# A change to a kernel

A Trainium2 kernel in raw Bass. Each change is traced through the code before it is run; then its result is given, and at the end why.

## The inputs

From the reference program:

~~~python
D_MODEL = 1024
BATCH = 1
SEQ = 512
DEPTH = 2
GRID_W = 64
CTX_LEN = 256
BRANCH_W = D_MODEL // 2
N_BRANCH = 3
M_HEADS = 4
M_DV = BRANCH_W // M_HEADS
M_DQK = M_DV // 2
M_CHUNK = 128
M_INIT = -1e30
POOL_GROUPS = 4
POOL_GC = BRANCH_W // POOL_GROUPS
POOL_WINDOWS = (2, 4, 8, 16)
NA_HEADS = 8
NA_DH = BRANCH_W // NA_HEADS
NA_KH = 8
NA_KW = 16
N_EXPERTS = 16
EXPERT_FF = D_MODEL
EC_FACTOR = 2
ROPE_BASE = 10000.0
RMS_EPS = 1e-6
N_MOD = 6
SPLIT_SIZES = (M_HEADS * M_DQK, M_HEADS * M_DQK, M_HEADS * M_DV, M_HEADS * M_DV, 4 * M_HEADS,
               POOL_GROUPS * POOL_GC, NA_HEADS * NA_DH, NA_HEADS * NA_DH, NA_HEADS * NA_DH,
               N_BRANCH * D_MODEL)
PROJ_W = sum(SPLIT_SIZES)
kernel_name = 'hybrid_mlstm_pool_natten_ecmoe_dit'
_drawn_inputs = setup_inputs
def setup_inputs(seed: int = 0) -> dict:
    key = jax.random.key(seed)
    ks = jax.random.split(key, 20)
    f32 = jnp.float32
    def nrm(k, shape, scale):
        return jax.random.normal(k, shape, f32) * scale
    D = D_MODEL
    lin = jnp.linspace(3.0, 6.0, M_HEADS, dtype=f32)
    gb_base = jnp.zeros((4, M_HEADS), f32).at[1].set(lin).at[3].set(lin)
    return {
        'x': nrm(ks[0], (BATCH, SEQ, D), 1.0),
        'c': nrm(ks[1], (BATCH, D), 1.0),
        'ctx': nrm(ks[2], (BATCH, CTX_LEN, D), 1.0),
        'c_ctx': nrm(ks[3], (D,), 1.0),
        'norm_gain': 1.0 + nrm(ks[4], (DEPTH, 4, D), 0.05),
        'ada_w': nrm(ks[5], (DEPTH, D, N_MOD * D), 0.5 * D ** -0.5),
        'ada_b': nrm(ks[6], (DEPTH, N_MOD * D), 0.02),
        'w_in': nrm(ks[7], (DEPTH, D, PROJ_W), D ** -0.5),
        'mlstm_gate_bias': gb_base[None] + nrm(ks[8], (DEPTH, 4, M_HEADS), 0.1),
        'pool_w': nrm(ks[9], (DEPTH, POOL_GROUPS, POOL_GC, POOL_GC), POOL_GC ** -0.5),
        'pool_scale': 1.0 + nrm(ks[10], (DEPTH, BRANCH_W), 0.1),
        'na_rpb': nrm(ks[11], (DEPTH, NA_HEADS, 2 * NA_KH - 1, 2 * NA_KW - 1), 0.1),
        'w_branch': nrm(ks[12], (DEPTH, N_BRANCH, BRANCH_W, D), BRANCH_W ** -0.5),
        'w_out': nrm(ks[13], (DEPTH, D, D), D ** -0.5),
        'router_w': nrm(ks[14], (DEPTH, D, N_EXPERTS), D ** -0.5),
        'w_gate': nrm(ks[15], (DEPTH, N_EXPERTS, D, EXPERT_FF), D ** -0.5),
        'w_up': nrm(ks[16], (DEPTH, N_EXPERTS, D, EXPERT_FF), D ** -0.5),
        'w_down': nrm(ks[17], (DEPTH, N_EXPERTS, EXPERT_FF, D), EXPERT_FF ** -0.5),
    }
def setup_inputs(seed=0):
    import zlib
    import numpy as np
    out = dict(_drawn_inputs(seed))
    spreads = {}
    factors = {'na_rpb': 3.789}
    for name, (base, spread) in spreads.items():
        noise = np.random.default_rng([zlib.crc32(name.encode()), seed]).standard_normal(out[name].shape)
        drawn = base * np.exp(spread * noise) if base else spread * noise
        out[name] = __import__('jax').numpy.asarray(drawn.astype(out[name].dtype))
    for name, factor in factors.items():
        out[name] = (out[name] * factor).astype(out[name].dtype)
    return out
~~~

## The kernel

This version passes the check below. Parts that the changes do not touch are left out, as marked.

~~~python
import concourse.bass as bass
from concourse import mybir
from contextlib import ExitStack
F32 = mybir.dt.float32
F32R = mybir.dt.float32r
U32 = mybir.dt.uint32
ALU = mybir.AluOpType
ACT = mybir.ActivationFunctionType
AX = mybir.AxisListType
D, S, CTX, DEPTH = 1024, 512, 256, 2
TOK = S + CTX
P = 128
KD = D // P
LT, CT = S // P, CTX // P
NT = LT + CT
BW = D // 2
KB = BW // P
MH, DV, DK = 4, 128, 64
# ... lines 19 to 30 left out
CI, CU, CL, CMF, CMB, CNM, CED, CCOS, CSIN, CSEL = 0, 128, 256, 384, 512, 640, 768, 832, 1088, 1344
# ... lines 32 to 53 left out
    half = DK // 2
# ... lines 55 to 64 left out
def build(nc, A, out):
    ctx = ExitStack()
    with ctx:
        def sb(name, width, dt=F32, parts=P):
            return ctx.enter_context(nc.sbuf_tensor(name, [parts, width], dt))
        made = {}
        def sem(name):
            if name not in made:
                made[name] = ctx.enter_context(nc.semaphore(name))
            return made[name]
# ... lines 75 to 87 left out
        hi_r = rounded("hi_r", NT * D, zone_at).rearrange("p (k t) -> p k t", k=KD)
        lo_r = rounded("lo_r", NT * D, x_at).rearrange("p (k t) -> p k t", k=KD)
# ... lines 90 to 100 left out
        def cut(area, off, pattern=None, width=None, parts=P, **k):
# ... lines 102 to 119 left out
        ident = cst[:, CI:CI + P]
# ... lines 121 to 133 left out
        cA = [sm(16, "p (k s) -> p k s", k=KD) for _ in range(2)]
        cG = [sm(16, "p (k s) -> p k s", k=KD) for _ in range(2)]
        def cS(l, i):
            return modc[l][:, 24 * i:24 * i + 8, :]
# ... lines 138 to 161 left out
        part = cut(zone, 28976, None, TOK)
# ... lines 163 to 201 left out
        pin = cut(zone, o, "p (g t) -> p g t", 4 * TOK, g=4); o += 4 * TOK
# ... lines 203 to 213 left out
        xn = cut(zone, 12288, "p (t d) -> p t d", 6144, t=NT)
        junk = cut(zone, 24600, None, 1024)
        affT = cut(zone, 24740, None, S, parts=128)
# ... lines 217 to 239 left out
        oh = cut(zone, 23296, None, S)
        iota = cut(zone, 28976, None, S)
# ... lines 242 to 245 left out
        PS = [ctx.enter_context(nc.psum_tensor(f"ps{i}", [P, 1024], F32)) for i in range(4)]
        def bank(j):
            return PS[j // 2][:, (j % 2) * 512:(j % 2) * 512 + 512]
        v_dram = [dram(f"v_dram{l}", (S, BW)) for l in range(DEPTH)]
        xn_dram = [dram(f"xn_dram{l}", (TOK, D)) for l in range(DEPTH)]
        x_dram = [dram(f"x_dram{l}", (S, D)) for l in range(DEPTH)]
        moe_dram = [dram("moe_lat", (S, D)), dram("moe_ctx", (CTX, D))]
# ... lines 253 to 256 left out
        def add(key, src, slot, pat, **k):
            filled[slot] += 1
            units[key] = (src, slot, filled[slot], pat, k)
# ... lines 260 to 262 left out
        ORDER = ((("ada", 0), 0), (("ada", 1), 1), (("ada", 2), 2), (("ada", 3), 3), (("qk", 0), 1), (("qk", 1), 2), (("v", 0), 0),
# ... lines 264 to 270 left out
        for l in range(DEPTH):
            def nxt(key, src, slot):
                add((l,) + key, src, slot, None)
            def half_cols(name, half):
                c = dict(qk=C_QK, v=C_V, o=C_O, kn=C_KN, qn=C_QN, vn=C_VN, pu=C_PU)[name]
                return w_in[l][512 * half:512 * half + 512, c:c + 512].rearrange("(k p) n -> p k n", p=P)
            for key, slot in ORDER:
                if key[0] == "ada":
                    nxt(("ada", l, key[1]), kn512(ada[l], 512 * key[1]), slot)
                else:
                    nxt(key, half_cols(*key), slot)
# ... lines 282 to 289 left out
        SPLITS = [(name, half) for name in ("qk", "v", "o", "kn", "qn", "vn", "pu") for half in HALVES.get(name, (0, 1))] \
            + [(name, q) for q in range(12) for name in ("bg", "wb")]
        NSP = len(SPLITS)
        PER = dict(half=7, h_hi=8, x_back=80, hss=1, hroot=1, m_nd=12, m_qcs=12, logit=6, wa_hi=7, wa_lo=7, x_new=6, x_T=6, xT_a=6, xT_d=6, xst=6, rstx=6, route=6, lg4=6, n3_ss=6, x_tile=6, xn_out=48, pu=4, pw_in=16, rope=4,
# ... lines 294 to 302 left out
        def n1_dve(l, what, n):
            return 18 * l + {"rstd": n + n // 2 + 1, "xn": n + n // 2 + 2, "scale": 10, "low": 11 + n}[what]
# ... lines 305 to 307 left out
        def nt(l):
            return NT if l == 0 else LT
        def TW(l):
            return P * nt(l)
        def streams(l):
            return [(0, 0, S)] + ([(1, S, CTX)] if l == 0 else [])
        def br_hi(b):
            return br_up[:, b] if b < 2 else br_lo[:, 0]
        def both():
            return [(0, 0, S), (1, S, CTX)]
# ... lines 318 to 327 left out
        def end_pe(l, name):
            return len(END_PE) * l + END_PE.index(name) + 1
        def end_dve(l, name):
            return len(END_DVE) * l + END_DVE.index(name) + 1
        def end_act(l, name):
            return len(END_ACT) * l + END_ACT.index(name) + 1
        def gate_pe(l, name):
# ... lines 335 to 340 stand in the diff
        def scan_outputs(l):
            return [(r, (FW, BWD)[r][st]) for st in range(6) for r in range(2) if (FW, BWD)[r][st] < nt(l)]
        def att_steps(l):
            st = [("L", hg, b, 2 * hg + i) for hg in range(2) for b in range(NB) for i in range(2)]
            if l == 0:
                st += [("C", hg, b, 2 * hg + i) for hg in range(2) for b in range(CT) for i in range(2)]
            return st
# ... lines 348 to 351 left out
        def _(pe):
            mm, tr = nc.tensor.matmul, nc.tensor.transpose
            def unit(key):
                src, slot, count, _, _ = units[key]
                pe.wait_ge(w_ready(slot), 16 * count)
                return slot_ap(slot)
            def k8(w):
                return w.rearrange("p (k n) -> p k n", k=KD)
            def split_unit(l, *key):
                pe.wait_ge(sem("w_lo"), l * NSP + SPLITS.index(key) + 1)
                s = units[(l,) + key][1]
                return [x(s, ring_r).rearrange("p (k n) -> p k n", k=4) for x in (unit_hi, unit_lo)]
            def rows3(dst, k, kk, t, w, start, stop, n0=0):
                for n, (a, b) in enumerate(((hi_r, w[0]), (hi_r, w[1]), (lo_r, w[0]))):
                    i = mm(dst[:, n0:512], a[:, k, t * P:(t + 1) * P], b[:, kk, n0:512], start=start and n == 0,
                           stop=stop and n == 2)
                return i
            def cols3(dst, k, kk, f, t0, tw, w, start, stop):
                for n, (a, b) in enumerate(((hi_r, w[0]), (hi_r, w[1]), (lo_r, w[0]))):
# ... lines 371 to 382 left out
            def ada_columns(l, g, b):
                pe.wait_ge(sem("ada_rows"), 3 * l + g + 1)
                for j in range(4):
                    i = tr(bank(b)[:, j * P:(j + 1) * P], modr[g][:, j, :], ident)
# ... lines 387 to 389 left out
            for l in range(DEPTH):
                first = l == 0
                if first:
                    pe.wait_ge(sem("stage_in"), 80 * DEPTH)
                    for j in range(DEPTH):
                        i = tr(bank(0)[:, j * P:j * P + NP_ROWS], stage[j][0:NP_ROWS, :], ident[0:NP_ROWS, 0:NP_ROWS])
                    i.then_inc(sem("stage_T"), 1)
                    pe.wait_ge(sem("csil"), 1)
                def early_columns(tiles=range(NT)):
                    for t in tiles:
                        if t % 2:
                            pe.wait_ge(sem("n1_dve"), n1_dve(l, "xn", t))
                        else:
                            pe.wait_ge(sem("n1_xn"), l * 3 + t // 2 + 1)
                        for k in range(3):
                            i = tr(PS[k][:, t * P:(t + 1) * P], xn[:, t, k * P:(k + 1) * P], ident)
                            if t == NT - 1:
                                i.then_inc(sem("n1_T"), 1)
                for j in range(4):
                    if first and j == 2:
                        early_columns()
                    if not first and j == 3:
                        early_columns(range(2))
                    ada_unit(l, j, 6)
# ... lines 414 to 427 stand in the diff
                        q = k % 4
                        for _, t0, tw in both():
                            i = mm(PS[3][32 * q:32 * q + 32, t0:t0 + tw], gw[:, k, :], src[:, k, t0:t0 + tw].bitcast(F32),
                                   start=(n < 4), stop=(n >= 12), skip_group_check=True)
                    i.then_inc(sem("narrow"), 1)
                b7 = bank(7)
                def select_gates():
# ... lines 435 to 446 left out
                def gate_rows():
                    pe.wait_ge(sem("gate_dve"), gate_dve(l, "ga"))
                    tr(b7[0:64, 192:320], ga.rearrange("p r c -> p (r c)"), ident).then_inc(sem("gate_pe"), 1)
                def maxima_back():
                    pe.wait_ge(sem("gate_dve"), gate_dve(l, "cm"))
                    mm(b7[:, 320:384], amx[0:64, 0:1].to_broadcast([64, P]), ident[0:64, 0:64], start=True, stop=True)
                    tr(b7[:, 384:448], cm, ident[0:64, 0:64]).then_inc(sem("gate_pe"), 1)
                def u_rows():
                    pe.wait_ge(sem("gate_dve"), gate_dve(l, "gexp"))
                    tr(b7[0:64, 192:320], ucol.rearrange("p r c -> p (r c)"), ident).then_inc(sem("gate_pe"), 1)
                def qk_turn(j):
# ... lines 458 to 462 left out
                    if j == 1:
                        pe.wait_ge(sem("gate_dve"), gate_dve(l, "uS"))
                    if j >= 2:
                        pe.wait_ge(sem("qkT"), l * PER["qkT"] + j - 1)
                    for x in range(0 if c < nt(l) else 2, 4):
                        i = tr(bank((5, 7)[j % 2])[:, x * P:(x + 1) * P], qk_tm[:, c, x * P:(x + 1) * P], ident)
                    i.then_inc(sem("qk_tr"), 1)
# ... lines 470 to 482 stand in the diff
                            for k in range(4):
                                i = rows3(bank(banks[t]), 4 * half + k, k, t, w, half == 0 and k == 0, half == 1 and k == 3,
                                          0 if u or t < nt(l) else 256)
                            if half:
                                i.then_inc(sem("proj"), 1)
                            elif t == NT - 1:
                                i.then_inc(sem("half"), 1)
                            if slot == 6:
                                select_gates()
                            if slot == 9:
                                gate_sums()
                            if slot == 10:
                                gate_rows()
                            if slot == 12:
                                maxima_back()
                            if slot == 14:
                                u_rows()
                            if 16 <= slot < 22:
                                qk_turn(slot - 16)
# ... lines 502 to 528 left out
                steps_out = [n for n in range(12) if (FW, BWD)[n % 2][n // 2] < nt(l)]
# ... lines 530 to 562 left out
                def head_cols(t):
# ... lines 564 to 566 left out
                    for j in range(KB):
                        i = tr(bank(4 + t % 2)[:, j * P:(j + 1) * P], hfin[t % 2][:, j * P:(j + 1) * P], ident)
                    i.then_inc(sem("mtr"), 1)
                for half in range(2):
                    w = split_unit(l, "o", half)
                    for t in range(nt(l)):
# ... lines 573 to 580 left out
                        for k in range(4):
                            i = rows3(bank(O_BANKS[t]), 4 * half + k, k, t, w, half == 0 and k == 0, half == 1 and k == 3)
# ... lines 583 to 586 left out
                        elif t == nt(l) - 1:
                            i.then_inc(sem("half"), 1)
                released[l, "o", 0] = ("half", l * PER["half"] + 3)
                released[l, "o", 1] = ("oproj", l * PER["oproj"] + nt(l))
                def features(name, tag, g0, sts, bank_free, order, ps=PS):
                    halves = HALVES.get(name, (0, 1))
                    for x, half in enumerate(halves):
                        w = split_unit(l, name, half)
# ... lines 595 to 603 left out
                                i.then_inc(sem("half"), 1)
                    released[l, name, halves[0]] = ("half", l * PER["half"] + SPLITS.index((name, 0)) // 2 + 1)
                    released[l, name, halves[1]] = (tag, l * PER[tag] + g0 + KB)
                def after_heads(n, f):
                    if n == 1:
                        head_cols(nt(l) - 1)
                    if f == 2:
                        pe.wait_ge(sem("mT"), l * PER["mT"] + nt(l))
# ... lines 612 to 622 left out
                def scores(n):
# ... lines 624 to 626 left out
                    for part in ((0, 1) if kind == "L" else (1,)):
                        for q in range(2):
                            q0 = 64 * q
                            sp_ = bank(2 * (n % 2) + q)
                            if part == 0:
                                mm(sp_[:, 0:256], qnL[q0:q0 + 64, f, b, :],
                                   knT[q0:q0 + 64, f, 0:S].rearrange("p (j c) -> p j c", c=GW)[:, :, KSTART[b]:KSTART[b] + KC],
                                   start=True, stop=True)
                            else:
                                qs = qnL[q0:q0 + 64, f, b, :] if kind == "L" else qnC[q0:q0 + 64, f, b * P:(b + 1) * P]
                                mm(sp_[:, 256:512], qs, knT[q0:q0 + 64, f, S:TOK], start=True, stop=True)\
                                    .then_inc(sem("a_s"), 1)
                def turn(n):
                    pe.wait_ge(sem("a_exp"), l * PER["a_exp"] + 2 * n + 2)
                    for q in range(2):
                        if n:
                            pe.wait_ge(sem(f"a_pT{q}"), l * PER[f"a_pT{q}"] + n)
                        for j in lo_cols(n):
                            i = tr(bank(4 + q)[:, j * P:(j + 1) * P], pr[n % 2][q][:, j * P:(j + 1) * P], ident)
                        i.then_inc(sem("a_tr"), 1)
                def values(n):
# ... lines 648 to 664 left out
                    for q in range(2):
                        x = 2 * (n % 2) + q
                        i = mm(b7[64 * q:64 * q + 64, (2 + n % 2) * P:(3 + n % 2) * P],
                               rrec[:, x:x + 1].to_broadcast([P, 64]), ident, start=True, stop=True)
# ... lines 669 to 674 left out
                w = [split_unit(l, "vn", half) for half in range(2)]
                for t in range(NT):
# ... lines 677 to 680 left out
                    for half in range(2):
                        for k in range(4):
                            i = rows3(bank(VN_BANKS[t]), 4 * half + k, k, t, w[half], half == 0 and k == 0, half == 1 and k == 3)
                        if half == 0 and t == NT - 1:
                            i.then_inc(sem("half"), 1)
# ... lines 686 to 824 left out
                for t in range(LT):
                    i = tr(bank(7)[0:2 * NE, t * P:(t + 1) * P], affn[:, t, :], ident)
                i.then_inc(sem("end_pe"), 1)
                pe.wait_ge(sem("end_dve"), end_dve(l, "affT"))
                for s in range(2):
                    for k in range(KD):
                        i = mm(PS[2 + s][:, k * P:(k + 1) * P], cG[1][:, k, s:s + 1].to_broadcast([P, P]), ident,
# ... lines 832 to 835 left out
                pair = ident[0:2 * NE, 0:2 * NE]
                tr(bank(1)[0:ns, 0:2 * NE], tif[:, 0:ns], pair)
                for x in range(2):
                    for g in range(len(SETS[l])):
                        c = (1 + 2 * x + g) * 2 * NE
                        i = tr(bank(1)[:, c:c + 2 * NE], twide[:, x, g, :], pair)
# ... lines 842 to 846 left out
                def gather_T(e, add_):
                    pe.wait_ge(sem("xe_in"), l * PER["xe_in"] + 16 * e + 16 * (1 + add_))
                    pe.sem_inc(sem("turn"), 1)
                    for k in range(KD):
                        i = tr(PS[0][:, k * 128:k * 128 + ns], rows_of(k), ident[0:ns, 0:ns])
# ... lines 852 to 864 left out
                def out_half(s, gi):
                    w = slot_ap(s).rearrange("p (k n) -> p k n", k=4)
                    _, _, M, G, _ = SETS[l][gi]
# ... lines 868 to 881 left out
                with pe.Fori(0, NE) as e:
# ... lines 883 to 907 left out
                    for b in range(4):
                        i = tr(bank(6)[:, b * P:(b + 1) * P], hidm[:, b:512:4] if near_rows(l) else hidm[:, b * P:(b + 1) * P], ident)
                    i.then_inc(sem("hid_T"), 1)
                    gather_T(e, 1)
                    if first:
                        pe.wait_ge(sem("hid_c"), e + 2)
                        pe.sem_inc(sem("turn"), 1)
                        for b in range(2):
                            i = tr(bank(7)[:, b * P:(b + 1) * P], hidm[:, 512 + b * P:512 + (b + 1) * P], ident)
# ... lines 917 to 930 left out
                if not first:
                    pe.wait_ge(sem("oh_add"), 4 * NE + 2)
                    pe.wait_ge(sem("xeT"), l * PER["xeT"] + NE + 1)
                    for t in range(LT):
                        if t == 3:
                            pe.wait_ge(sem("ytm"), l * PER["ytm"] + NE + 1)
                        for j in range(2):
                            mm(PS[LAST_PS[t]][:, 512 * j:512 * j + 512], ident, xn[:, t, 512 * j:512 * j + 512], start=True, stop=False)
# ... lines 939 to 941 left out
                        for j in range(2):
                            i = mm(PS[LAST_PS[t]][:, 512 * j:512 * j + 512], oh[64 * j:64 * j + 64, t * P:(t + 1) * P],
# ... lines 944 to 946 left out
        def _(act):
# ... lines 948 to 953 left out
            def split(l, h):
                _, slot, count, _, _ = units[(l,) + SPLITS[h]]
                act.wait_ge(w_ready(slot), 16 * count)
                A_(unit_hi(slot, ring_r), unit_lo(slot), ACT.Copy).then_inc(sem("w_hi"), 1)
            def ada_rows(l, g, b):
                act.wait_ge(sem("ada_done"), 12 * l + 4 * g + 4)
                A_(modr[g], bank(b).rearrange("p (u n) -> p u n", u=4), ACT.Copy).then_inc(sem("ada_rows"), 1)
# ... lines 961 to 969 left out
            for l in range(DEPTH):
# ... lines 971 to 975 left out
                def row_root(t):
                    link(A_(junk, x_sb[:, t, :], ACT.Square, accum_out=ssx[:, t:t + 1]))
                    A_(ssx[:, t:t + 1], ssx[:, t:t + 1], ACT.Sqrt, bias=epsc, scale=1.0 / D).then_inc(sem("n1_ss"), 1)
                def row_scaled(t):
                    act.wait_ge(sem("n1_dve"), n1_dve(l, "rstd", t))
                    A_(xn[:, t, :], x_sb[:, t, :], ACT.Copy, scale=rstd[:, t:t + 1]).then_inc(sem("n1_xn"), 1)
# ... lines 982 to 989 left out
                else:
                    A_(amx, epsc, ACT.Sqrt)
                    for t in range(NT + 1):
                        if t < NT:
                            act.wait_ge(sem(f"moe_in{t}"), 16)
                            link(A_(junk, xn[:, t, :], ACT.Square, accum_out=ss[:, t:t + 1]))
                            A_(ss[:, t:t + 1], ss[:, t:t + 1], ACT.Sqrt, bias=epsc, scale=1.0 / D).then_inc(sem("n3_ss"), 1)
                        if t == 5:
                            ada_rows(l, 0, 6)
                        if t:
                            act.wait_ge(sem("x_tile"), t)
                            row_root(t - 1)
                        if t in (3, 5):
                            row_scaled(t - 3)
                    row_scaled(4)
# ... lines 1005 to 1015 stand in the diff
                def u_load(u):
                    r, c = outs[u]
                    st = (FW, BWD)[r].index(c)
                    src = u_dram[l][32 * r + 4 * st:32 * r + 4 * st + 4, :].rearrange("(o h) t -> o (h t)", o=1)
                    act.dma_start(U[u % 3], src.to_broadcast([P, 512])).then_inc(sem(f"U_in{u % 3}"), 16)
                outs = scan_outputs(l)
                for t in range(NT):
                    act.wait_ge(sem("proj"), l * PER["proj"] + t + 1)
                    if t < nt(l):
                        A_(qk_tm[:, t, 0:256], bank(QK_BANKS[t])[:, 0:256], ACT.Copy, scale=DK ** -0.5)
                    A_(qk_tm[:, t, 256:512], bank(QK_BANKS[t])[:, 256:512], ACT.Copy).then_inc(sem("proj_out"), 1)
                    if t == 0:
                        act.wait_ge(sem("gate_dve"), gate_dve(l, "fabs"))
                        link(A_(gt1[:, :, 0:24], gt1[:, :, 0:24], ACT.Exp, scale=-1.0))
                        A_(gt1[:, :, 0:24], gt1[:, :, 0:24], ACT.Ln, bias=1.0).then_inc(sem("softp"), 1)
# ... lines 1031 to 1040 left out
                def turned(j):
# ... lines 1042 to 1044 left out
                    if c < nt(l):
                        A_(qT[:, :, c * P:(c + 1) * P], b4[:, 0:2, :], ACT.Copy)
                    A_(kT[:, :, c * P:(c + 1) * P], b4[:, 2:4, :], ACT.Copy).then_inc(sem("qkT"), 1)
                def decays(u):
# ... lines 1049 to 1051 left out
                    for h in range(MH):
                        i = A_(U[u % 3][:, h * P:(h + 1) * P], U[u % 3][:, h * P:(h + 1) * P], ACT.Exp,
                               bias=ga[:, r, 4 * st + h:4 * st + h + 1])
# ... lines 1055 to 1060 left out
                for t in range(NT):
                    act.wait_ge(sem("proj"), l * PER["proj"] + NT + t + 1)
                    A_(v_ext[:, t, :, 0:DV], bank(V_BANKS[t]).rearrange("p (h n) -> p h n", h=MH), ACT.Copy)\
# ... lines 1064 to 1068 left out
                summed = [(FW, BWD)[n % 2][n // 2] for n in range(12) if (FW, BWD)[n % 2][n // 2] < nt(l)
# ... lines 1070 to 1076 left out
                for n in range(12):
                    r, c = n % 2, (FW, BWD)[n % 2][n // 2]
                    if c < nt(l):
# ... lines 1080 to 1086 left out
                        for h in range(MH):
                            x0 = 129 * (h // 2)
                            i = A_(qcs[u % 2][:, h, :], bank(2 + h % 2)[:, x0:x0 + 129], ACT.Copy,
# ... lines 1090 to 1097 left out
                    if n >= 2:
                        c = (FW, BWD)[n % 2][n // 2 - 1]
                        if c < nt(l) and not first_visit(n % 2, c):
# ... lines 1101 to 1105 left out
                A_(hss[:, 0:4 * nt(l)], hss[:, 0:4 * nt(l)], ACT.Sqrt, bias=epsc, scale=1.0 / DV).then_inc(sem("hroot"), 1)
# ... lines 1107 to 1114 left out
                for t in range(nt(l)):
                    if t + 1 < nt(l):
# ... lines 1117 to 1120 left out
                    A_(brT[:, 0, :, t * P:(t + 1) * P], bank(4 + t % 2).rearrange("p (j t) -> p j t", j=KB), ACT.Copy)\
# ... lines 1122 to 1124 left out
                for f in KN_ORDER[l]:
                    act.wait_ge(sem("np"), l * PER["np"] + g + 1)
                    A_(knT[:, f, :], PS[f][:, 0:TOK], ACT.Copy).then_inc(sem("np_out"), 1)
# ... lines 1128 to 1131 left out
                for f in KN_ORDER[l]:
                    act.wait_ge(sem("np"), l * PER["np"] + g + 1)
                    if first:
                        A_(qnC[:, f, :], PS[f][:, S:TOK], ACT.Copy, scale=DH ** -0.5)
                    A_(qnL[:, f].rearrange("p b (r q) -> p b r q", r=ROWS),
                       PS[f][:, 0:S].rearrange("p (r b q) -> p b r q", r=ROWS, b=NB)[:, :, :, ::-1], ACT.Copy, scale=DH ** -0.5)\
# ... lines 1138 to 1142 left out
                def probs(n):
# ... lines 1144 to 1146 left out
                    for q in range(2):
                        x = 2 * (n % 2) + q
                        act.wait_ge(sem("a_max"), l * PER["a_max"] + 2 * n + q + 1)
                        A_(pr[n % 2][q][:, lo:512], bank(x)[:, lo:512], ACT.Exp, bias=nmx[:, x:x + 1],
                           accum_out=rsum[:, x:x + 1]).then_inc(sem("a_exp"), 1)
                def rows_B(grp):
# ... lines 1153 to 1155 left out
                    A_(rowB[grp % 2], bank(6 + grp % 2)[:, 256:512], ACT.Copy).then_inc(sem("a_B"), 1)
# ... lines 1157 to 1159 left out
                for t in range(NT):
# ... lines 1161 to 1163 left out
                    A_(vstage[t % 2] if t < LT else vctx[:, t - LT, :], bank(VN_BANKS[t]), ACT.Copy).then_inc(sem("np_out"), 1)
# ... lines 1165 to 1167 left out
                for n in range(len(steps)):
# ... lines 1169 to 1174 left out
                    A_(prT[n % 2][0][:, lo:512], bank(4)[:, lo:512], ACT.Copy).then_inc(sem("a_pT0"), 1)
# ... lines 1176 to 1181 left out
                for n, f in enumerate(POOL_ORDER):
                    act.wait_ge(sem("pup"), l * PER["pup"] + n + 1)
                    A_(pu[:, f, LCOL:LCOL + S], PS[3 - f][:, 0:S], ACT.Copy)
                    if first:
                        A_(pu[:, f, CCOL:CCOL + CTX], PS[3 - f][:, S:TOK], ACT.Copy)
                    act.drain().then_inc(sem("pu"), 1)
                for n, gi in enumerate(POOL_ORDER):
                    act.wait_ge(sem("pmap"), l * PER["pmap"] + n + 1)
                    A_(brT[:, 1, gi, 0:TW(l)], PS[2 * (n % 2)][:, 0:TW(l)], ACT.Copy, scale=pcol[l][:, 96 + gi:97 + gi])\
                        .then_inc(sem("pool_out"), 1)
                def branch_hi(b, k):
                    A_(br_hi(b)[:, k, 0:TW(l)], brT[:, b, k, 0:TW(l)], ACT.Copy).then_inc(sem("br_hi"), 1)
                def split_branch(q):
                    act.wait_ge(sem(f"mg_in{q % 2}"), 16 * (6 * l + q // 2 + 1))
                    A_(branch_w(q, True, ring_r), branch_w(q, False), ACT.Copy).then_inc(sem("w_hi"), 1)
# ... lines 1197 to 1199 left out
                for n in range(3 * KD):
# ... lines 1201 to 1212 left out
                    A_(sg[f % 2][:, 0:TW(l)], PS[(f % 2) * 2 + 1][:, 0:TW(l)], ACT.Sigmoid).then_inc(sem("mg_sg"), 1)
                    if bi < 2 and 1 <= f <= KB:
                        branch_hi(bi + 1, f - 1)
                    if n in (19, 21):
                        act.wait_ge(sem("x_back"), l * PER["x_back"] + 32)
                        A_(wo_hi(0, n // 21), wo_lo(0, n // 21, False), ACT.Copy).then_inc(sem("br_hi"), 1)
                def wout_hi(h):
                    act.wait_ge(w_ready(1), 16 * units[l, "wout", 1][2])
                    A_(wo_hi(1, h), wo_lo(1, h, False), ACT.Copy).then_inc(sem("br_hi"), 1)
                act.wait_ge(sem("mg_added"), (l + 1) * PER["mg_added"])
                for t in WA_ORDER[:1 + nt(l)]:
                    if t is None:
                        act.wait_ge(sem("end_dve"), end_dve(l, "acc7"))
                        A_(hi_r[:, KD - 1, 0:TW(l)], acc[:, KD - 1, 0:TW(l)], ACT.Copy).then_inc(sem("wa_hi"), 1)
                        wout_hi(0)
                        wout_hi(1)
                    else:
                        A_(hi_r[:, 0:KD - 1, t * P:(t + 1) * P], acc[:, 0:KD - 1, t * P:(t + 1) * P], ACT.Copy)\
                            .then_inc(sem("wa_hi"), 1)
                A_(amx, epsc, ACT.Sqrt)
                def x_half(t):
# ... lines 1234 to 1236 left out
                    A_(xT[t % 2][:, 0:4, :], bank(4).rearrange("p (k t) -> p k t", k=4), ACT.Copy).then_inc(sem("xT_a"), 1)
                def x_scaled(t):
# ... lines 1239 to 1241 left out
                    A_(xst[t % 2], x_sb[:, t, :], ACT.Copy, scale=rstx[:, t:t + 1]).then_inc(sem("xst"), 1)
                def y_root(t):
                    act.wait_ge(sem("y"), l * PER["y"] + t + 1)
                    A_(yjunk, PS[t % 2][:, :], ACT.Square, accum_out=ss[:, t:t + 1]).then_inc(sem("yss"), 1)
                    act.wait_ge(sem("yss"), l * PER["yss"] + 2 * t + 1)
                    A_(ss[:, t:t + 1], ss[:, t:t + 1], ACT.Sqrt, bias=epsc, scale=1.0 / D).then_inc(sem("yss"), 1)
                def x_square(t):
                    act.wait_ge(sem("x_new"), l * PER["x_new"] + t + 1)
                    link(A_(yjunk, x_sb[:, t, :], ACT.Square, accum_out=ssx[:, t:t + 1]))
                    A_(ssx[:, t:t + 1], ssx[:, t:t + 1], ACT.Sqrt, bias=epsc, scale=1.0 / D).then_inc(sem("n2_ss"), 1)
                def quarters(t):
# ... lines 1253 to 1255 left out
                    A_(lg4[t % 2], bank(6)[:, 0:P], ACT.Copy).then_inc(sem("lg4"), 1)
                n_t = nt(l)
# ... lines 1258 to 1277 left out
                A_(aexp[:, 0:nt(l)], aexp[:, 0:nt(l)], ACT.Exp).then_inc(sem("end_act"), 1)
                for s in range(len(streams(l))):
                    act.wait_ge(sem("end_pe"), end_pe(l, ("grow0", "grow1")[s]))
                    i = A_(grow[:, s, :], PS[2 + s][:, :], ACT.Copy)
# ... lines 1282 to 1284 left out
                def act_expert(e):
# ... lines 1286 to 1296 left out
                    A_(hidL.rearrange("p b g m -> p (b g m)"), bank(6), ACT.Copy).then_inc(sem("hidL"), 1)
# ... lines 1298 to 1301 left out
                    i = A_(ytm[:, 0:512], bank(3), ACT.Copy, scale=gcur[:, 0:1])
                    if first:
                        i = A_(ytm[:, 512:768], bank(5)[:, 0:256], ACT.Copy, scale=gcur[:, 1:2])
                    i.then_inc(sem("ytm"), 1)
                def put_held(n):
                    act.wait_ge(sem("held_in"), 32 if n == 0 else 80)
                    at_ = 0
                    for area, o, rows in HELD[n][1]:
                        i = A_(slot_ap(5)[:, at_:at_ + 1024 * rows], area[:, o:o + 1024 * rows], ACT.Copy)
# ... lines 1311 to 1324 left out
                if not first:
                    A_(amx, epsc, ACT.Sqrt)
                    for t in range(LT):
                        act.wait_ge(sem("y_last"), t + 1)
                        A_(junk, PS[LAST_PS[t]][:, :], ACT.Square, accum_out=ss[:, t:t + 1]).then_inc(sem("last_sq"), 1)
                        act.wait_ge(sem("last_sq"), t + 1)
                        A_(ss[:, t:t + 1], ss[:, t:t + 1], ACT.Sqrt, bias=epsc, scale=1.0 / D).then_inc(sem("n3_ss"), 1)
        @block.vector
        def _(dve):
# ... lines 1334 to 1346 left out
            def in_scale(l, i):
                gcol = pcol[l][:, 16:48].rearrange("p (g k) -> p g k", g=4)
                link(V.tensor_tensor(cA[i], modc[l][:, 24 * i + 8:24 * i + 16, :],
                                     gcol[:, 2 * i, :].unsqueeze(2).to_broadcast([P, 8, 2]), ALU.mult))
            def first_scale(l, b):
# ... lines 1352 to 1356 left out
                link(V.tensor_tensor(cA[0].rearrange("p (u q) s -> p u q s", u=2), src[:, 2:4],
# ... lines 1358 to 1362 left out
            def add_experts(l, t):
# ... lines 1364 to 1367 left out
                V.tensor_tensor(gained[t % 2], xn[:, t, :], grow[:, t // LT, :], ALU.mult)
# ... lines 1369 to 1383 left out
            for l in range(DEPTH):
# ... lines 1385 to 1393 left out
                def row_scaled(t):
                    dve.wait_ge(sem("n1_ss"), l * NT + t + 1)
                    V.reciprocal(rstd[:, t:t + 1], ssx[:, t:t + 1]).then_inc(sem("n1_dve"), 1)
                    dve.wait_ge(sem("n1_dve"), n1_dve(l, "rstd", t))
                    if t % 2:
                        V.tensor_scalar(xn[:, t, :], x_sb[:, t, :], rstd[:, t:t + 1], None, ALU.mult).then_inc(sem("n1_dve"), 1)
# ... lines 1400 to 1405 left out
                        add_experts(l - 1, t)
                        if t:
                            row_scaled(t - 1)
                    row_scaled(NT - 1)
                ada_cols(l, 0, 7)
                first_scale(l, 7)
                dve.sem_inc(sem("n1_dve"), 1)
                def low_parts(k):
# ... lines 1414 to 1424 stand in the diff
                low_parts(KD - 1)
                V.memset(v_ext[:, :, :, DV:DV + 1], 1.0)
                V.memset(Cst, 0.0)
                V.memset(mprev[:, :, 0:4], NEG)
                dve.wait_ge(sem("gate_pe"), gate_pe(l, "gsel"))
                dve.wait_ge(sem("gw_in"), 48 * (l + 1))
                b7 = bank(7)
                g4 = gates.rearrange("p (r c x) -> p r c x", r=2, c=NT)
# ... lines 1433 to 1443 left out
                V.tensor_tensor(lf[:, :, 0:24], lf[:, :, 0:24], gt1[:, :, 0:24], ALU.subtract).then_inc(sem("gate_dve"), 1)
                dve.wait_ge(sem("gate_pe"), gate_pe(l, "gsum"))
                gb = b7[:, 96:144].rearrange("p (r c) -> p r c", r=2)
                for r in range(2):
                    i = V.tensor_tensor(steps4(ga)[:, r], g4[:, r, :, 0:4], gb[:, r].rearrange("p (c h) -> p c h", h=MH), ALU.subtract)
# ... lines 1449 to 1466 left out
                V.tensor_tensor(a24[5], a24[0], a24[3], ALU.subtract)
                V.tensor_tensor(a24[6], a24[4], a24[1], ALU.subtract)
                V.tensor_tensor(a24[7], a24[0], a24[1], ALU.subtract)
                V.scalar_tensor_tensor(a24[8], gb, -1.0, a24[3], ALU.mult, ALU.subtract)
# ... lines 1471 to 1473 left out
                for t in range(LT):
                    dve.wait_ge(sem("proj_out"), l * PER["proj_out"] + t + 1)
                    qk = qk_tm[:, t, :].rearrange("p (h d) -> p h d", d=DK)
                    cos = cst[:, CCOS + t * DK:CCOS + (t + 1) * DK]
                    sin = cst[:, CSIN + t * DK:CSIN + (t + 1) * DK]
                    V.tensor_tensor(t_rope[0].rearrange("p (h d) -> p h d", d=DK), qk,
# ... lines 1480 to 1496 left out
                def decayed_scores(u):
                    dve.wait_ge(sem("m_s"), l * PER["m_s"] + u + 1)
                    dve.wait_ge(sem("m_D"), l * PER["m_D"] + u + 1)
                    V.tensor_tensor(by_parity(sdT[u % 2]), two(PS[2], P), by_parity(U[u % 3]), ALU.mult)\
                        .then_inc(sem("m_sd"), 1)
                decayed_scores(0)
                for n in range(12):
                    st, r = n // 2, n % 2
                    c = (FW, BWD)[r][st]
                    outp = c < nt(l)
# ... lines 1507 to 1517 left out
                    if outp:
# ... lines 1519 to 1525 left out
                        V.tensor_tensor(heads_by_parity(nd), heads_by_parity(qcs[u % 2]), two(PS[0], 129), ALU.add)\
# ... lines 1527 to 1540 left out
                link(V.reciprocal(hrr[:, 0:4 * nt(l)], hss[:, 0:4 * nt(l)]))
                for t in range(nt(l)):
# ... lines 1543 to 1553 left out
                def fin(grp):
# ... lines 1555 to 1557 left out
                    if kind == "L":
                        dst = brT[:, 2, 2 * hg:2 * hg + 2, 0:S].rearrange("p f (r b q) -> p f r b q", r=ROWS, b=NB)[:, :, :, b, ::-1]
                        src, mul = [x.rearrange("p (f r q) -> p f r q", f=2, r=ROWS) for x in (src, mul)]
                    else:
                        dst = brT[:, 2, 2 * hg:2 * hg + 2, S + b * P:S + (b + 1) * P]
# ... lines 1563 to 1589 left out
                for s, _, _ in streams(l):
                    i = V.tensor_tensor(rwA[s][:, :, 0:NE], rw, cA[1][:, :, s:s + 1].to_broadcast([P, KD, NE]), ALU.mult)
# ... lines 1592 to 1608 left out
                V.memset(pu[:, :, LCOL + S:CCOL], 0.0)
# ... lines 1610 to 1614 left out
                for n, gi in enumerate(POOL_ORDER):
# ... lines 1616 to 1622 left out
                    for _, base, cnt in [(0, LCOL, S)] + ([(1, CCOL, CTX)] if first else []):
# ... lines 1624 to 1637 left out
                def acc_lo(t):
                    dve.wait_ge(sem("wa_hi"), wa(l, t))
                    cols = slice(t * P, (t + 1) * P)
                    V.tensor_tensor(acc_r[:, 0:KD - 1, cols], acc[:, 0:KD - 1, cols], hi_r[:, 0:KD - 1, cols].bitcast(F32),
                                    ALU.subtract).then_inc(sem("wa_lo"), 1)
# ... lines 1643 to 1660 left out
                V.tensor_tensor(acc_r[:, KD - 1, 0:TW(l)], acc[:, KD - 1, 0:TW(l)], hi_r[:, KD - 1, 0:TW(l)].bitcast(F32),
                                ALU.subtract).then_inc(sem("wa_lo"), 1)
# ... lines 1663 to 1727 left out
                V.tensor_copy(affT[0:2 * NE], bank(7)[0:2 * NE, 0:S]).then_inc(sem("end_dve"), 1)
# ... lines 1729 to 1791 left out
                if not first:
                    for x in range(2):
                        dve.wait_ge(sem(f"xn_out{x}"), l * PER["xn_out"] + 8 * nt(l))
# ... lines 1795 to 1841 left out
        def _(pool):
            G = nc.gpsimd
            def split(l, h, parts=1):
                slot = units[(l,) + SPLITS[h]][1]
                if h < 2:
                    pool.wait_ge(w_ready(slot), 16 * units[(l,) + SPLITS[h]][2])
                    G.tensor_copy(unit_hi(slot, ring_r), unit_lo(slot)).then_inc(sem("p_hi"), 1)
# ... lines 1849 to 1857 left out
            for l in range(DEPTH):
                first = l == 0
                if not first:
                    pool.wait_ge(sem("n1_dve"), n1_dve(l, "xn", NT - 1))
# ... lines 1862 to 1892 left out
                for h in range(5, 12):
                    if h == 7:
                        pool.wait_ge(sem("hfin"), l * PER["hfin"] + nt(l))
# ... lines 1896 to 1951 left out
                for x in range(2):
                    pool.wait_ge(sem(f"xn_out{x}"), l * PER["xn_out"] + 8 * nt(l))
# ... lines 1954 to 1983 left out
        def _(sp):
            last = [None] * 6
            def load(key):
                src, slot, count, _, _ = units[key]
                if last[slot]:
                    sp.wait_ge(sem(last[slot][0]), last[slot][1])
                nk = src.shape[1]
                dst = slot_ap(slot)[:, 0:nk * src.shape[2]]
                sp.dma_start(dst.rearrange("p (k n) -> p k n", k=nk), src).then_inc(w_ready(slot), 16)
                last[slot] = released[key]
            for l in range(DEPTH):
# ... lines 1995 to 2021 left out
                for key in [k_ for k_ in units if k_[0] == l and k_[1] not in ("bg", "wout") and not early(k_)]:
# ... lines 2023 to 2033 left out
                    if key[1:] == ("vn", 0):
                        for t in range(NT if l == 0 else 0):
                            sp.dma_start(moe_dram[t // LT][t % LT * P:(t % LT + 1) * P, :], A["zeros"]).then_inc(sem("fills_in"), 16)
                        sp.wait_ge(sem("mtr"), l * PER["mtr"] + nt(l))
# ... lines 2038 to 2090 left out
                for s in range(6):
                    if s < 3:
                        sp.wait_ge(sem(last[s][0]), last[s][1])
                    elif s == 4:
                        for x in range(2):
                            sp.wait_ge(sem(f"xn_out{x}"), l * PER["xn_out"] + 8 * nt(l))
                        sp.wait_ge(sem("logit"), l * PER["logit"] + nt(l))
# ... lines 2098 to 2130 left out
                if l == 0:
                    for t in range(nt(l)):
                        if t % LT == 0:
                            sp.wait_ge(sem(("y_lat", "y_ctx")[t // LT]), 16 * NE)
                        sp.dma_start(xn[:, t, :], moe_dram[t // LT][t % LT * P:(t % LT + 1) * P, :]).then_inc(sem(f"moe_in{t}"), 16)
# ... lines 2136 to 2167 left out
~~~

## The check

Each version is built for the chip and then run in the instruction-level simulator with its race detector on. The run must end, and the outputs must be finite and agree with the reference within bounds. A version can fail by a data race, a semaphore race, a deadlock, NaN or inf, wrong values, a read of memory that it has not written, or a refusal by the build. The simulator fills memory that was never written with NaN and refuses most reads of bytes that still belong to an earlier tile.

## Change 1, to the kernel above

~~~diff
--- before.py
+++ after.py
@@ -335,6 +335,7 @@
             return len(GATE_PE) * l + GATE_PE.index(name) + 1
         def gate_dve(l, name):
             return len(GATE_DVE) * l + GATE_DVE.index(name) + 1
+        N1_PS = (0, 1, 2, 3, 1, 2, 3, 2)
         QK_BANKS, V_BANKS = (0, 1, 2, 3, 4, 5), (6, 0, 1, 2, 3, 4)
         def first_visit(r, c):
             return (FW.index(c) < BWD.index(c)) == (r == 0)
@@ -414,14 +415,25 @@
                 ada_columns(l, 0, 7)
                 if not first:
                     early_columns(range(2, NT))
-                for k in range(3, KD):
+                def late_columns(k):
                     if k == 3:
                         pe.wait_ge(sem("n1_dve"), n1_dve(l, "scale", 0))
-                    if k >= 4:
-                        pe.wait_ge(sem("n1_dve"), n1_dve(l, "low", k - 4))
+                    else:
+                        pe.wait_ge(sem("n1_dve"), n1_dve(l, "low", k - 3 if k < 7 else 5))
                     for t in range(NT):
-                        i = tr(PS[k % 4][:, t * P:(t + 1) * P], xn[:, t, k * P:(k + 1) * P], ident)
+                        i = tr(PS[N1_PS[k]][:, t * P:(t + 1) * P], xn[:, t, k * P:(k + 1) * P], ident)
                     i.then_inc(sem("n1_T"), 1)
+                def first_columns():
+                    w = split_unit(l, "qk", 0)
+                    for k in range(4):
+                        pe.wait_ge(sem("n1_dve"), n1_dve(l, "low", k))
+                        if k:
+                            late_columns(k + 3)
+                        for t in range(2):
+                            rows3(bank(QK_BANKS[t]), k, k, t, w, k == 0, False, 0 if t < nt(l) else 256)
+                    return w
+                late_columns(3)
+                w_first = first_columns()
                 def gate_weights():
                     pe.wait_ge(sem("gw_in"), 48 * (l + 1))
                     for n, (src, k) in enumerate([(src, k) for src in (hi_r, lo_r) for k in range(KD)]):
@@ -470,13 +482,17 @@
                 for u, name in enumerate(("qk", "v")):
                     banks = (QK_BANKS, V_BANKS)[u]
                     for half in range(2):
-                        w = split_unit(l, name, half)
+                        w = split_unit(l, name, half) if u or half else w_first
                         for t in range(NT):
+                            if u == half == 0 and t < 2:
+                                continue
                             if u and half == 0 and t:
                                 pe.wait_ge(sem("proj_out"), l * PER["proj_out"] + t)
                             slot = 12 * u + 6 * half + t
-                            if slot < 6 and slot % 2 == 0:
-                                pe.wait_ge(sem("n1_dve"), n1_dve(l, "low", 4 + slot // 2))
+                            if slot in (2, 4):
+                                pe.wait_ge(sem("n1_dve"), n1_dve(l, "low", 4 if slot == 2 else 7))
+                            if slot == 3:
+                                late_columns(7)
                             if slot == 6:
                                 pe.wait_ge(sem("n1_dve"), n1_dve(l, "low", KD - 1))
                                 gate_weights()
@@ -1005,11 +1021,11 @@
                 act.wait_ge(sem("n1_dve"), n1_dve(l, "scale", 0))
                 for k in range(KD):
                     act.wait_ge(sem("n1_T"), l * KD + k + 1)
-                    A_(PS[k % 4][:, 0:S], PS[k % 4][:, 0:S], ACT.Identity, bias=cS(l, 0)[:, k, 0:1],
+                    A_(PS[N1_PS[k]][:, 0:S], PS[N1_PS[k]][:, 0:S], ACT.Identity, bias=cS(l, 0)[:, k, 0:1],
                        scale=cA[0][:, k, 0:1]).then_inc(sem("n1_colL"), 1)
                     act.wait_ge(sem("n1_colL"), l * KD + k + 1)
                     act.wait_ge(sem("n1_colC"), l * KD + k + 1)
-                    A_(hi_r[:, k, :], PS[k % 4][:, 0:TOK], ACT.Copy).then_inc(sem("h_hi"), 1)
+                    A_(hi_r[:, k, :], PS[N1_PS[k]][:, 0:TOK], ACT.Copy).then_inc(sem("h_hi"), 1)
                 split(l, 2)
                 act.wait_ge(sem("narrow"), l + 1)
                 A_(part, PS[3][:, 0:TOK], ACT.Copy).then_inc(sem("part"), 1)
@@ -1414,11 +1430,11 @@
                     dve.wait_ge(sem("h_hi"), l * PER["h_hi"] + k + 1)
                     if k == 0 and not first:
                         dve.wait_ge(sem("x_out"), 16 * LT)
-                    V.tensor_tensor(lo_r[:, k, :], PS[k % 4][:, 0:TOK], hi_r[:, k, :].bitcast(F32), ALU.subtract)\
+                    V.tensor_tensor(lo_r[:, k, :], PS[N1_PS[k]][:, 0:TOK], hi_r[:, k, :].bitcast(F32), ALU.subtract)\
                         .then_inc(sem("n1_dve"), 1)
                 for k in range(KD):
                     dve.wait_ge(sem("n1_T"), l * KD + k + 1)
-                    V.tensor_scalar(PS[k % 4][:, S:TOK], PS[k % 4][:, S:TOK], cA[0][:, k, 1:2], cS(l, 0)[:, k, 1:2],
+                    V.tensor_scalar(PS[N1_PS[k]][:, S:TOK], PS[N1_PS[k]][:, S:TOK], cA[0][:, k, 1:2], cS(l, 0)[:, k, 1:2],
                                     ALU.mult, ALU.add).then_inc(sem("n1_colC"), 1)
                     if k:
                         low_parts(k - 1)
~~~

### Trace

1. Hunks in order.
 - Hunk 1 adds `N1_PS = (0, 1, 2, 3, 1, 2, 3, 2)`, the PSUM tensor of each column block k.
 - Hunk 2 (PE) turns the loop over k=3..7 into `late_columns(k)` with new `n1_dve` waits. It adds `first_columns()`, which takes the `qk` half 0 weights early and multiplies tiles 0 and 1 into banks 0 and 1.
 - Hunk 3 (PE) reuses `w_first`, skips slots 0 and 1, changes the waits at slots 2 and 4, and puts `late_columns(7)` at slot 3.
 - Hunk 4 (ACT) and hunk 5 (DVE) index `PS[N1_PS[k]]` where `PS[k % 4]` stood.

2. Names and Python scope. `N1_PS` is bound in `build`, before the engine blocks run. `late_columns` and `first_columns` use `l`, `xn`, `tr`, `rows3`, `split_unit`, `QK_BANKS`, all in scope, and their `t` and `i` are local, so the call at slot 3 does not disturb the outer `t`. The test `u == half == 0 and t < 2` is true only for slots 0 and 1. All printed `slot` actions begin at 6, so the `continue` drops none of them.

3. Does each block wait for the previous owner of its PSUM tensor? `n1_dve` per layer is 18: scale is 10 and low n is 11+n, so low 0..7 are 11..18.
 - k=3, PS[3]: waits scale, as before, after the bank 6 and 7 work of the ada rows.
 - k=4, PS[1], owned by k=1: the wait is low k-3 = low 1 (12).
 - k=5, PS[2], owned by k=2: low 2 (13).
 - k=6, PS[3], owned by k=3: low 3 (14).
 - k=7, PS[2], now owned by k=5: the special case gives low 5 (16).
 Low n is the DVE subtraction that reads PS of block n, and DVE reaches it only after `dve.wait_ge(sem("h_hi"), ...+ k + 1)`, ACT's last read of that block. Both readers are therefore finished. The special case for 7 matches the table; low 4 would have been one block short.

4. Do ACT and DVE meet in one bank? ACT's Identity writes columns 0:512 (bank 2i), and DVE's colC writes 512:768 (bank 2i+1). ACT's Copy of both waits for colL and colC of the same k. DVE runs colC(k), then low(k-1), so low(k-1) may overlap ACT on block k. That needs adjacent table entries to differ: 0-1, 1-2, 2-3, 3-1, 1-2, 2-3, 3-2 all do. The Trainium skill's PSUM page makes same-bank, same-quadrant access by two engines an error; here the tensors, hence banks, are distinct.

5. Is PS[0] free when the projection enters it? `QK_BANKS[0]` and `[1]` are banks 0 and 1, that is PS[0]. The table uses PS[0] only for k=0. `first_columns` at k=0 waits low 0 before the first matmul, and by step 3 ACT and DVE are then done there. From that point ACT and DVE work in PS[1], PS[2], PS[3] until `proj`.

6. Are the operands ready? At trip k of `first_columns`, `rows3(..., k, k, t, w, ...)` reads `hi_r[:, k]`, `lo_r[:, k]` and weight block k. The wait low k covers `lo_r`, and `hi_r` through DVE's own `h_hi` wait. Meanwhile ACT and DVE write other k slices. The weights come through `split_unit(l, "qk", 0)`, which waits `w_lo` at `l * NSP + 1`, the same wait moved earlier.

7. Accumulation. For bank 0: k=0, n=0 has start True; the other eleven matmuls of half 0 have start False and stop False; half 1 adds with stop at k=3. The sequence equals the old one for half 0, where `stop` was also False. Between them PE writes bank 1 and transposes into PS[1] to PS[3]. By the PSUM page a start clears bits only in its own 2 KiB bank, so the open sums in banks 0 and 1 survive. Each tile receives half 0 once, because slots 0 and 1 are skipped later, and slots 6 and 7 start nothing afresh.

8. Remaining slots. Slot 2 (bank 2, PS[1]) waits low 4, and k=4 is the last block in PS[1]. Slot 3 uses bank 3 of the same tensor, after `late_columns(7)` has been issued into PS[2]. Slot 4 (bank 4, PS[2]) waits low 7, the last user of PS[2]; slot 5 follows. Slot 6 waits low 7 before `gate_weights` writes PS[3], whose last block was k=6. Slots 2 to 5 multiply only k 0..3, guaranteed by low 3.

9. Could the interleaving deadlock? `n1_T` still rises in k order: 3 from the early blocks, 4 for k=3, then 5, 6, 7 and 8. DVE reaches low k only after colC(k+1), which needs `n1_T` for k+1.
 - low 0 needs block 1, low 1 block 2, low 2 block 3: all issued before or at `late_columns(3)`.
 - low 3 needs block 4, issued at trip k=1, after low 1.
 - Trip 2 waits low 2 and issues block 5; trip 3 waits low 3 and issues block 6.
 - Slot 2 waits low 4, needing block 5; slot 3 waits low 5, needing block 6. Both are issued.
 - Slot 4 waits low 7: DVE calls `low_parts(KD - 1)` after the loop, with block 7 issued at slot 3.
 No cycle appears among PE, ACT and DVE.

10. Does `w_lo` for `qk` half 0 depend on blocks 4..7? It is now awaited before they are transposed, so such a dependence would hang. ACT's printed `split(l, 2)` follows its k loop, but that is index 2, v half 0. Index 0 is served where pool's `if h < 2:` copies after `w_ready`. The printed pool wait before it is xn of NT-1, value 9, which precedes scale. The weight load goes into slot 1 after ada unit 1, which PE runs before `late_columns(3)`. The lines that increment `w_lo`, and parts of pool and SP, are left out; nothing printed ties them to a late block.

11. Semaphore counts. `half` is incremented at t = NT-1 = 5 in half 0, not skipped; `proj` is incremented in half 1 for all t, `n1_T` eight times per layer, `h_hi` and `n1_colL` once per k. No total changes, so layer 1's offsets hold. Its `early_columns` at j of 3 is untouched.

12. Weighing. No fault follows from the printed lines. The riskiest new access is block 7's transpose into PS[2] while block 5 may still be read, and the wait on low 5 closes it. The main remaining doubt is the early `w_lo` wait, whose producer is partly unseen. The forecast is that the version passes.

Verdict before the run: it passes the check (chance of passing: 88 in 100).

### Result

The version passed the check. It also gave the right result on a Trainium2 chip.

## Why change 1 passed

A near version deadlocked:

~~~text
DeadlockException: Deadlock detected!
simulate(): machine quiescent with 59 timeline(s) still parked — deadlock:
  core 0 I-10771: parked on SemWait { wait: SyncWait { sync_type: semaphore, id: 110, ant_name: Some("n1_T"), wait_mode: sem_ge_imm, wait_value: Some(8), wait_reg: None }, receive_overhead_ns: 7 }
  core 0 I-12921: parked on SemWait { wait: SyncWait { sync_type: semaphore, id: 205, ant_name: Some("w_hi"), wait_mode: sem_ge_imm, wait_value: Some(1), wait_reg: None }, receive_overhead_ns: 35 }
[cut]
~~~

From that version to this one:

~~~diff
--- before.py
+++ after.py
@@ -336,5 +336,5 @@
         def gate_dve(l, name):
             return len(GATE_DVE) * l + GATE_DVE.index(name) + 1
-        N1_PS = (0, 1, 2, 3, 1, 2, 3, 3)
+        N1_PS = (0, 1, 2, 3, 1, 2, 3, 2)
         QK_BANKS, V_BANKS = (0, 1, 2, 3, 4, 5), (6, 0, 1, 2, 3, 4)
         def first_visit(r, c):
@@ -420,5 +420,5 @@
                         pe.wait_ge(sem("n1_dve"), n1_dve(l, "scale", 0))
                     else:
-                        pe.wait_ge(sem("n1_dve"), n1_dve(l, "low", {4: 1, 5: 2, 6: 3, 7: 6}[k]))
+                        pe.wait_ge(sem("n1_dve"), n1_dve(l, "low", k - 3 if k < 7 else 5))
                     for t in range(NT):
                         i = tr(PS[N1_PS[k]][:, t * P:(t + 1) * P], xn[:, t, k * P:(k + 1) * P], ident)
@@ -491,5 +491,5 @@
                             slot = 12 * u + 6 * half + t
                             if slot in (2, 4):
-                                pe.wait_ge(sem("n1_dve"), n1_dve(l, "low", 4 if slot == 2 else 5))
+                                pe.wait_ge(sem("n1_dve"), n1_dve(l, "low", 4 if slot == 2 else 7))
                             if slot == 3:
                                 late_columns(7)
~~~

The fragile place is the wait in front of block 7's transposes. On DVE, pass k of the loop first waits `n1_T` at `l * KD + k + 1`, and only then does `if k:` call `low_parts(k - 1)`. So "low" 6 is signalled after block 7 has been transposed. Before that transpose PE may await "low" 5 at the latest. That rule comes from the code.

The near version put block 7 in PS[3] with `N1_PS = (0, 1, 2, 3, 1, 2, 3, 3)`. Its previous owner there is block 6, so PE waited for "low" 6, which itself needs block 7. The message shows this as `n1_T` parked at wait value 8, which is 0 * 8 + 7 + 1 in layer 0. I-10771 is likely the ACT or DVE wait; the engine is not named. The `w_hi` wait for 1 is likely a consequence: the printed ACT `split(l, 2)` stands after its k loop.

The passing version puts block 7 in PS[2], last owned by block 5, and `k - 3 if k < 7 else 5` waits for "low" 5. DVE signals that after block 6, which PE issued in the last trip of `first_columns`. ACT and DVE have both finished with block 5 by then, so PS[2] is free and the chain can advance.

The trace in hindsight. Step 9 decided it: it listed which block each "low" needs and found block 6 already issued when slot 3 waits for "low" 5. Step 3 supplied the matching ownership of PS[2]. Step 12 named overwriting block 5 as the riskiest access; the near version shows that the opposite error, waiting one block too late, hangs.

Step 2 says too much with "All printed `slot` actions begin at 6": the diff itself acts at slots 2, 3 and 4. Its conclusion stands, because only slots 0 and 1 are skipped.

Step 10's "xn of NT-1, value 9" is right as an offset within the layer, the way step 3 counts. It leaves out that the wait stands under `if not first`, so it runs only in layer 1, where the awaited value is 18 + 5 + 2 + 2 = 27.

Step 10 also rested on left-out lines for the producer of `w_lo`. The pass settles that the early wait does not hang, in the simulator and, with a right result, on the chip.

To carry over. When a PSUM rotation is reordered across engines, check each reuse wait both ways: it must cover the previous owner's last read, and its signal must not itself need the block about to be written.
